# A change to a kernel

A Trainium2 kernel in raw Bass. Each change is traced through the code before it is run; then its result is given, and at the end why.

## The inputs

From the reference program:

~~~python
D_MODEL = 1024
BATCH = 1
SEQ = 512
DEPTH = 2
MIX_WIDTH = 2 * D_MODEL
HEAD_DIM = 64
BLOCK = 128
SWA_HEADS = (MIX_WIDTH // 4) // HEAD_DIM
SWA_KV_HEADS = SWA_HEADS // 4
SWA_WINDOW = 128
FOX_HEADS = (MIX_WIDTH // 4) // HEAD_DIM
SSM_HEAD_DIM = 64
SSM_HEADS = (MIX_WIDTH // 2) // SSM_HEAD_DIM
SSM_GROUPS = 2
SSM_STATE = 128
SSM_CONV = 4
SSM_CHUNK = 128
MEM_TOKENS = 256
MEM_HEADS = 4
MEM_HEAD_DIM = D_MODEL // MEM_HEADS
ROPE_THETA = 10000.0
EPS = 1e-6
NEG_INF = -1e30
SWA_W = SWA_HEADS * HEAD_DIM
SWA_KV_W = SWA_KV_HEADS * HEAD_DIM
FOX_W = FOX_HEADS * HEAD_DIM
SSM_W = SSM_HEADS * SSM_HEAD_DIM
SSM_BC_W = SSM_GROUPS * SSM_STATE
SSM_CONV_W = SSM_W + 2 * SSM_BC_W
IN_SPLITS = (SWA_W, SWA_KV_W, SWA_KV_W, SWA_W,
             FOX_W, FOX_W, FOX_W, FOX_HEADS, FOX_W,
             SSM_W, SSM_CONV_W, SSM_HEADS)
IN_W = SWA_W + 2 * SWA_KV_W + SWA_W + 4 * FOX_W + FOX_HEADS + SSM_W + SSM_CONV_W + SSM_HEADS
GRID_W = 64
CTX_LEN = 256
NA_HEADS = 6
def setup_inputs(seed=0):
    out = dict(first_inputs(seed))
    for name, value in second_inputs(seed + 1).items():
        if name != "x":
            out[name + "_2"] = value
    return out
def setup_inputs(seed=0):
    import zlib
    import numpy as np
    out = dict(_drawn_inputs(seed))
    spreads = {}
    factors = {'swa_sinks': 8.0,
     'ssm_norm_w': 2.934,
     'norm_xq_w': 8.0,
     'norm_mem_w': 8.0,
     'ctx_2': 2.879,
     'na_q_norm_2': 8.0,
     'na_k_norm_2': 8.0,
     'na_rpb_2': 6.704,
     'hg_norm_2': 2.961}
    for name, (base, spread) in spreads.items():
        noise = np.random.default_rng([zlib.crc32(name.encode()), seed]).standard_normal(out[name].shape)
        drawn = base * np.exp(spread * noise) if base else spread * noise
        out[name] = jnp.asarray(drawn.astype(out[name].dtype))
    for name, factor in factors.items():
        out[name] = (out[name] * factor).astype(out[name].dtype)
    return out
~~~

## The kernel

This version passes the check below. Parts that the changes do not touch are left out, as marked.

~~~python
import concourse.bass as bass
from concourse import mybir
from contextlib import ExitStack
import numpy as np
P = 128
D_MODEL, SEQ, DEPTH, MEM, CTX = 1024, 512, 2, 256, 256
KT = D_MODEL // P
ALL = SEQ + CTX
HD = 64
EPS = 1e-6
NEG = -1e30
GRID, NA_COLS, RPB_ROWS = 64, 16, 15
# ... lines 13 to 35 left out
def build(nc, names, out):
# ... lines 37 to 40 left out
    with ctx:
# ... lines 42 to 60 left out
        acc_o = sb("acc_o", ALL)
# ... lines 62 to 66 left out
        banks = [ctx.enter_context(nc.psum_tensor(f"bank{i}", [P, 512], f32)) for i in range(8)]
# ... lines 68 to 74 left out
        def sem(name):
            return ctx.enter_context(nc.semaphore(name))
        w_loaded = [sem(f"w_loaded{i}") for i in range(RING + 12)]
        tokens_turned = sem("tokens_turned")
        tokens_stored = sem("tokens_stored")
        slots_ready = sem("slots_ready")
        rows_in = [sem(f"rows_in{n}") for n in range(3)]
        w_turn = sem("w_turn")
        x_in = [sem(f"x_in{i}") for i in range(4)]
        first_consts_in = sem("first_consts_in")
        params_in = sem("params_in")
        rest_in = sem("rest_in")
        out_done = sem("out_done")
        ctx_in = sem("ctx_in")
        table_in = sem("table_in")
        table_room = sem("table_room")
        cond_ready = sem("cond_ready")
        mod_rows_ready = sem("mod_rows_ready")
        one_hot_ready = sem("one_hot_ready")
        gather_read = sem("gather_read")
        zeros_made = sem("zeros_made")
        zeros_stored = sem("zeros_stored")
        rows_scaled = sem("rows_scaled")
        rows_added = sem("rows_added")
        sums_in = sem("sums_in")
        quarters_ready = sem("quarters_ready")
        one_hot_read = sem("one_hot_read")
        scaled_ready = sem("scaled_ready")
        gates_ready = sem("gates_ready")
        inputs_read = sem("inputs_read")
        differences_ready = sem("differences_ready")
        keys_read = sem("keys_read")
        key_exp_ready = sem("key_exp_ready")
        levels_read = sem("levels_read")
        sums_zeroed = sem("sums_zeroed")
        state_ready = sem("state_ready")
        product_done = sem("product_done")
        result_ready = sem("result_ready")
        full_for_act, full_for_dve = sem("full_for_act"), sem("full_for_dve")
        freed_by_act, freed_by_dve = sem("freed_by_act"), sem("freed_by_dve")
        act_step, dve_step = sem("act_step"), sem("dve_step")
        squares_ready = sem("squares_ready")
        root_ready = sem("root_ready")
        head_ready = sem("head_ready")
        conv_full = sem("conv_full")
        conv_freed = sem("conv_freed")
        operand_ready = sem("operand_ready")
        max_ready = sem("max_ready")
        exp_ready = sem("exp_ready")
        prob_ready = sem("prob_ready")
        act_input = sem("act_input")
        act_output = sem("act_output")
        raw_ready = sem("raw_ready")
        head_done = sem("head_done")
        memory_read = sem("memory_read")
        UNITS = {"swa": 10, "fox": 17, "ssm": 20, "mod": 48, "out1": 16, "mem": 32,
                 "na": 15, "hgrn": 15, "out2": 8, "moe": 1 + N_EXPERTS * EXPERT_UNITS}
        PHASES = list(UNITS)
        ORDER = [(1, l, p) for l in range(DEPTH) for p in PHASES[:6]] + [(2, l, p) for l in range(DEPTH) for p in PHASES[6:]]
        OUT_ROOM, TOKEN_ROOM, INPUT_ROOM = range(RING, RING + 6), range(RING + 6, RING + 8), range(RING + 8, RING + 12)
        def room(slot):
            if slot < RING:
# ... lines 137 to 164 left out
        class Engine:
# ... lines 166 to 170 left out
            def notify(self, s):
                self.done[s.name] = self.done.get(s.name, 0) + 1
                self.eng.sem_inc(s, 1)
            def link(self, ins, s=None, wait=True):
                s = s or self.step
                self.done[s.name] = self.done.get(s.name, 0) + 1
                ins.then_inc(s, 1)
                if wait:
                    self.eng.wait_ge(s, self.done[s.name])
# ... lines 180 to 344 left out
        N_CH = ALL // P
        FLOW = ([4, 5, 0, 1, 2, 3], [5, 4, 3, 2, 1, 0])
        PASSES = [(p, d) for p in range(HG_PAIRS) for d in range(2)]
        def chunk_ends(p, d):
            return hg_a[d][:, p, :].rearrange("p (c n) -> p c n", c=N_CH)[:, :, P - 1 if d == 0 else 0]
# ... lines 350 to 352 left out
        def key_difference(eng, i):
            p, d = PASSES[i]
            by = lambda v: v.rearrange("p (c n) -> p c n", c=N_CH)
            ends = chunk_ends(p, d).rearrange("p (c n) -> p c n", n=1).to_broadcast([P, N_CH, P])
# ... lines 357 to 378 left out
        def wanted(l, chunk):
            return need_ctx(l) or chunk < T // P
# ... lines 381 to 432 left out
        hidden_t = [v.rearrange("p (k s) -> p k s", k=4) for v in (rstd[:, 0:512], flat(12032, 512), acc_o[:, 0:512])]
# ... lines 434 to 458 left out
        def pe_second(pe, me, claim, freed, all_read, mm, weights, project, project_tokens, quarter_squares, add_quarters, attention, unit):
            def project2(b, src, reader="act", fresh=False, parts=range(2)):
# ... lines 461 to 463 left out
                for s in parts:
# ... lines 465 to 470 left out
                    ins.then_inc(full_for_act if reader == "act" else full_for_dve, 1)
            def tokens2(b, src, grid=None):
# ... lines 473 to 475 left out
                for j in range(6):
# ... lines 477 to 482 left out
                    if j in (3, 5):
                        ins.then_inc(full_for_act, 1)
# ... lines 485 to 493 left out
            def hgrn(l):
                def head_sums(p):
                    pe.wait_ge(squares_ready, me.nth(squares_ready))
                    for s in parts_of(l):
                        claim(4 + s, "act")
                        mm(banks[4 + s][:, 0:(T, CTX)[s]], cst(C_HEADS), head_norm_at(l)[p][0][:, SPANS[s]], True,
                           True).then_inc(full_for_act, 1)
                for i, (p, d) in enumerate(PASSES):
                    scaled = level_sets(l)[i % 2]
                    pe.wait_ge(operand_ready, me.nth(operand_ready))
                    for s in range(2):
# ... lines 505 to 508 left out
                        ins.then_inc(full_for_act, 1)
# ... lines 510 to 512 left out
                    for ci in range(N_CH + 1):
                        if ci < N_CH:
                            c = FLOW[d][ci]
                            cs = slice(c * P, (c + 1) * P)
                            if wanted(l, c):
                                for n in range(8):
                                    for hh in range(2):
                                        r, b = slice(hh * 64, hh * 64 + 64), 2 * hh + n // 4
                                        if n % 4 == 0:
                                            claim(b, "product")
                                            made[c, hh, n // 4] = freed["product"]
                                        a, bb = ((scaled[n][r, cs], scaled[n][r, cs]) if n < 7 else
                                                 (hg_z[r, 3 * d + p, cs], hg_q[r, p, cs]))
                                        ins = mm(banks[b][:, n % 4 * P:(n % 4 + 1) * P], a, bb, True, True)
                                        if n % 4 == 3:
                                            ins.then_inc(full_for_dve, 1)
                                        if len(made) == 1:
                                            ins.then_inc(keys_read, 1)
                        if ci < N_CH - 1:
                            if ci == 0:
                                pe.wait_ge(freed_by_act, keys_by_token)
                            claim(6 + ci % 2, "state")
                            for hh in range(2):
                                of = slice(hh * HD, hh * HD + HD)
                                ins = mm(banks[6 + ci % 2][of, 0:HD], k_tok[:, c * P + hh * HD:c * P + hh * HD + HD],
                                         hg_v[:, c, p * P + hh * HD:p * P + hh * HD + HD], True, True)
                            ins.then_inc(full_for_dve, 1)
                        if ci == 0 and i in (2, 4):
                            head_sums(p - 1)
                        if ci >= 1:
                            c = FLOW[d][ci - 1]
                            cs = slice(c * P, (c + 1) * P)
                            b = 4 + (ci - 1) % 2
                            if not wanted(l, c):
# ... lines 547 to 553 stand in the diff
                            for n in range(4):
                                for hh in range(2):
                                    of = slice(hh * HD, hh * HD + HD)
                                    if n == 0:
                                        if ci >= 2:
                                            mm(banks[b][of, 0:P], states[(ci - 1) % 2][of, :], q_exp[of, cs], True, False)
                                        pe.wait_ge(product_done, made[c, hh, 1])
                                    ins = mm(banks[b][of, 0:P], hg_v[:, c, p * P + hh * 64:p * P + hh * 64 + 64],
# ... lines 562 to 568 stand in the diff
                w = weights()
                for s in range(1 + both):
                    claim(s, "act")
                    for k in range(KT):
                        tile_ready()
                        of = slice(32 * (k % 4), 32 * (k % 4) + 32)
                        ins = mm(banks[s][of, 0:(T, CTX)[s]], w[:, k, 0:32], h[:, k, SPANS[s]], k < 4, k >= 4)
                        if s == 0 and k == 0:
                            ins.then_inc(w_turn, 1)
                    ins.then_inc(full_for_act, 1)
                parts_read = freed["act"]
                def turn_tokens(groups):
                    for n in groups:
                        b, j, g = 4 + n % 4, n // 2, n % 2
                        claim(b, "act")
                        for k in range(4):
                            ins = nc.tensor.transpose(banks[b][:, k * P:(k + 1) * P], h[:, 4 * g + k, j * P:(j + 1) * P],
                                                      ident)
                        ins.then_inc(full_for_act, 1)
                turn_tokens(range(2))
                pe.wait_ge(freed_by_act, parts_read)
                claim(2, "dve")
                for j in range(n_tok):
                    ins = mm(banks[2][:, j * 16:j * 16 + 16], logit_parts[:, j * P:(j + 1) * P], cst(C_EXPERTS, 16), True, True)
                ins.then_inc(full_for_dve, 1)
                turn_tokens(range(2, 6))
                pe.wait_ge(operand_ready, me.nth(operand_ready))
                for s in range(1 + both):
# ... lines 597 to 601 left out
                    ins.then_inc(full_for_dve, 1)
# ... lines 603 to 609 left out
                ins.then_inc(full_for_dve, 1)
                all_read("act")
                def slot_tokens():
# ... lines 613 to 619 left out
                    ins.then_inc(full_for_dve, 1)
                def turn_rows():
                    at["rows"] = at.get("rows", 0) + 1
                    for n in range(2 * (2 + both)):
# ... lines 624 to 630 left out
                        ins.then_inc(full_for_act, 1)
                    return freed["act"]
                def transpose_one_hots(q):
                    for n in [*(n for n, _ in spread_of(both, q)), *[2] * both]:
# ... lines 635 to 638 left out
                        ins.then_inc(full_for_act, 1)
                def scatter(q, written):
                    for f in range(KT):
# ... lines 642 to 647 left out
                        ins.then_inc(full_for_dve, 1)
                        yield
                def expert_pass(what, operand, rounds, reader, between=None):
                    base = first_bank[what]
                    groups = slot_groups(both)
                    for r in range(rounds):
                        w = []
                        for g, (bank, wide, members) in enumerate(groups):
                            if r == 0:
                                claim(base + bank, None)
                            while len(w) <= members[-1]:
                                w.append(weights(2))
                            for kk in range(2):
                                for n, e in enumerate(members):
                                    k = 2 * r + kk
                                    ins = mm(banks[base + bank][wide * n:wide * n + wide, :], operand(e, k, wide),
                                             w[e][:, kk, :], k == 0, k == 2 * rounds - 1)
                                    if n == 0 and kk == 0 and (g == 0 or bank == 1):
                                        ins.then_inc(w_turn, 1 if g == 0 else 2)
                                    elif n == 0 and kk == 1 and bank == 1:
                                        ins.then_inc(w_turn, 1)
                            if r == rounds - 1:
                                ins.then_inc(full_for_act if reader == "act" else full_for_dve, 1)
                                claim(base + bank, reader)
# ... lines 672 to 683 left out
                def transpose_hidden():
                    for n, (m, _, _) in enumerate(slot_groups(both)):
# ... lines 686 to 690 left out
                        ins.then_inc(full_for_act, 1)
# ... lines 692 to 728 left out
                for f in range(KT):
# ... lines 730 to 736 left out
                    ins.then_inc(full_for_dve, 1)
                pe.wait_ge(sums_in, 16)
                for f in range(KT):
# ... lines 740 to 746 left out
                    ins.then_inc(full_for_dve, 1)
            def second_layer(l):
                norms()
                def head_sum(n):
                    pe.wait_ge(squares_ready, me.nth(squares_ready))
                    for s in head_parts(l, n):
                        claim(4 + s, "act")
                        mm(banks[4 + s][:, 0:(T, CTX)[s]], cst(C_HEADS), head_sq[n][:, SPANS[s]], True,
                           True).then_inc(full_for_act, 1)
                def rotation(n):
                    pe.wait_ge(head_ready, me.nth(head_ready))
                    for s in head_parts(l, n):
                        claim(6 + s, "dve")
                        mm(banks[6 + s][:, 0:(T, CTX)[s]], cst(C_ROT2), (na_q if n < 3 else na_k)[:, n % 3, SPANS[s]],
                           True, True).then_inc(full_for_dve, 1)
# ... lines 762 to 809 left out
        def act_second(act, me, A, bank_full, evacuate, squares, quarters, deviations, logs, attention):
            def await_input():
                act.wait_ge(act_input, me.nth(act_input))
            def norms(l, shift, both=True, fresh=True):
# ... lines 814 to 825 left out
                for s in range(1 + both):
                    for k in range(KT):
                        await_input()
                        o = h[:, k, SPANS[s]]
                        if s == both and k == KT - 1:
                            me.link(A(o, o, ACT.Identity, bias=modc(l, shift, k, s)))
                            me.notify(operand_ready)
                        else:
                            me.link(A(o, o, ACT.Identity, bias=modc(l, shift, k, s)), operand_ready, wait=False)
            def evacuate2(b, dst, func=ACT.Copy, parts=range(2), **kw):
                for s in parts:
                    evacuate(dst[:, SPANS[s]], banks[b + s][:, 0:(T, CTX)[s]], func, **kw)
            def evacuate_tokens(b, dst, n):
                for s in range(2):
                    m = (4, 2)[s]
                    evacuate(dst[:, 4 * s:4 * s + m, n * P:(n + 1) * P],
# ... lines 842 to 847 left out
                    me.link(A(lbv[:, 6:12], lbv[:, 6:12], ACT.Ln, bias=1.0))
                act.wait_ge(freed_by_act, me.done["freed_by_act"])
                e = hg_a[d][:, :, :]
                me.link(A(e, hg_z[:, 3 * d:3 * d + 3, :], ACT.Abs))
                me.link(A(e, e, ACT.Exp, scale=-1.0))
                me.link(A(e, e, ACT.Ln, bias=1.0), act_output, wait=False)
            def gate_keys(d):
                await_input()
                k = hg_z[:, 3 * d:3 * d + 3, :]
                me.link(A(k, k, ACT.Exp), act_output, wait=False)
                for n in range(3):
                    await_input()
                    e = hg_tmp[(3 * d + n) % 4]
                    me.link(A(e, e, ACT.Abs))
                    me.link(A(e, e, ACT.Exp, scale=-1.0))
                    me.link(A(e, e, ACT.Ln, bias=1.0), act_output, wait=False)
            def exponentials(l, i):
                w = slice(0, width(l))
                def difference():
                    if i == 0:
                        await_input()
                    else:
                        act.wait_ge(differences_ready, me.nth(differences_ready))
                difference()
                me.link(A(k_exp, k_exp, ACT.Exp), key_exp_ready if i else act_output, wait=False)
                for n in range(7):
# ... lines 874 to 879 stand in the diff
                    me.link(A(head_norm_at(l)[p][0][:, w], acc_o[:, w], ACT.Square), squares_ready, wait=False)
                def head_deviations(p):
                    o = head_norm_at(l)[p][1]
                    for s in parts_of(l):
                        bank_full()
                        me.link(A(o[:, SPANS[s]], banks[4 + s][:, 0:(T, CTX)[s]], ACT.Ln, scale=1.0 / HD, bias=EPS),
                                freed_by_act, wait=s == parts_of(l)[-1])
                    me.link(A(o[:, w], o[:, w], ACT.Exp, scale=-0.5), root_ready, wait=False)
                for i, (p, d) in enumerate(PASSES):
                    if i > 0:
                        await_input()
                    if i in (2, 4):
                        head_squares(p - 1)
                    me.link(A(q_exp[:, w], hg_a[d][:, p, w], ACT.Exp), wait=False)
                    me.link(A(last_dec, chunk_ends(p, d), ACT.Exp), act_output, wait=False)
                    for s in range(2):
                        m = (4, 2)[s]
                        evacuate(k_tok[:, 4 * s * P:(4 * s + m) * P], banks[4 + s][:, 0:m * P])
                    if i in (2, 4):
                        head_deviations(p - 1)
                    if i + 1 < len(PASSES):
                        exponentials(l, i + 1)
                await_input()
                head_squares(HG_PAIRS - 1)
                head_deviations(HG_PAIRS - 1)
            def experts(both):
                n_tok = 6 if both else 4
                for s in range(1 + both):
                    evacuate(logit_parts[:, SPANS[s]], banks[s][:, 0:(T, CTX)[s]])
                for n in range(2 * n_tok):
# ... lines 910 to 913 left out
                    evacuate(h_tok[:, j, g * 512:(g + 1) * 512], banks[4 + n % 4][:, :])
                    if g:
                        act.wait_ge(freed_by_act, me.done["freed_by_act"])
                        me.notify(tokens_turned)
                def gathered_out(q):
                    for n in range(6 if both else 4):
                        bank_full()
                        g = slice(4 * (n % 2), 4 * (n % 2) + 4)
                        bank = banks[6 + n % 2][:, :]
                        if n < 4:
                            me.link(A(gathered[q % 2][n // 2][:, :, g, 0:CAP].rearrange("p e k s -> p k e s"),
                                      bank.rearrange("p (k e s) -> p k e s", k=4, e=2), ACT.Copy), freed_by_act, wait=False)
                        else:
                            quad = bank.rearrange("p (k e s) -> p k e s", k=4, e=4)
# ... lines 928 to 931 left out
                    me.notify(gather_read)
                def gate_out(q):
                    for m, _, _ in slot_groups(both):
                        bank_full()
                        me.link(A(hidden[m], banks[first_bank["gate", q] + m][:, :], ACT.Silu), freed_by_act)
                        me.notify(act_output)
                def hidden_out():
                    for n, (m, _, _) in enumerate(slot_groups(both)):
                        evacuate(hidden_t[m], banks[6 + n % 2][:, :].rearrange("p (k s) -> p k s", k=4))
                def spread_out(q):
                    for n, o in spread_of(both, q):
                        evacuate(o, banks[6 + n][:, :])
                    if both:
                        evacuate(spread_c[q], banks[6][:, 0:CTX])
                    me.notify(one_hot_read)
                def down_out(q, half):
                    cols = slice(half * 512, half * 512 + 512)
                    for m, _, _ in slot_groups(both):
                        o = out_c[:, q, cols] if m == 2 else out_e[:, 2 * q + m, cols]
                        evacuate(o, banks[first_bank[f"down{half}", q] + m][:, :])
# ... lines 952 to 954 left out
                for q in range(N_QUADS):
# ... lines 956 to 963 left out
                    if both and q + 1 < N_QUADS:
                        act.wait_ge(freed_by_act, me.done["freed_by_act"])
                        me.notify(rows_scaled)
            def second_layer(l):
                logs()
                norms(l, 0, True, l == 0)
                def head_deviations(n):
                    w = slice(0, width(l) if n < 3 else ALL)
                    for s in head_parts(l, n):
                        bank_full()
# ... lines 974 to 1009 left out
                me.notify(inputs_read)
# ... lines 1011 to 1022 left out
        def dve_second(dve, me, V, bank_full, await_, norm, attention):
# ... lines 1024 to 1032 left out
            def add_gated(l, gate, order, both):
                for n in range(KT):
                    for s in range(1 + both):
                        bank_full()
                        o = x[:, n, SPANS[s]]
                        me.link(V.scalar_tensor_tensor(out=o, in0=banks[order(n) + s][:, 0:(T, CTX)[s]],
                                                       scalar=modc(l, gate, n, s), in1=o, op0=ALU.mult, op1=ALU.add),
                                freed_by_dve)
                    if n % 2:
                        me.notify(act_input)
            def conv(l):
                z, at = conv_in, (1, T + 3)
                me.link(V.memset(z, 0.0))
                for n in range(6):
                    for s in parts_of(l):
                        bank = banks[7][:, 0:(T, CTX)[s]]
                        zz = z[:, at[s]:at[s] + (T, CTX)[s]]
                        await_(conv_full)
                        if n % 3 == 0:
                            me.link(V.tensor_copy(zz, bank), conv_freed)
                        elif n % 3 == 1:
                            me.link(V.tensor_tensor(zz, zz, bank, ALU.mult), conv_freed)
                        else:
# ... lines 1056 to 1064 left out
                            me.link(V.tensor_tensor(o, o, bank, ALU.mult), conv_freed)
                        yield
            def head_norms(l):
# ... lines 1068 to 1075 left out
                for n in range(6):
                    for s in head_parts(l, n):
                        t = (na_q if n < 3 else na_k)[:, n % 3, SPANS[s]]
                        tmp, turned = acc_o[:, SPANS[s]], rstd[:, SPANS[s]]
                        bank_full()
                        bank = banks[6 + s][:, 0:(T, CTX)[s]]
                        if n < 3:
                            me.link(V.scalar_tensor_tensor(out=tmp, in0=bank, scalar=HD ** -0.5, in1=sin[:, SPANS[s]],
                                                           op0=ALU.mult, op1=ALU.mult), freed_by_dve)
                            me.link(V.scalar_tensor_tensor(out=turned, in0=t, scalar=HD ** -0.5, in1=cos[:, SPANS[s]],
                                                           op0=ALU.mult, op1=ALU.mult))
                        else:
                            me.link(V.tensor_tensor(tmp, bank, sin[:, SPANS[s]], ALU.mult), freed_by_dve)
# ... lines 1089 to 1094 left out
                me.notify(operand_ready)
            def gates(l):
# ... lines 1097 to 1100 left out
                me.notify(act_input)
# ... lines 1102 to 1110 left out
                for d in range(2):
# ... lines 1112 to 1123 left out
                    for n in range(3):
# ... lines 1125 to 1128 left out
                        for c in range(N_CH):
# ... lines 1130 to 1134 left out
                me.notify(gates_ready)
            def hgrn(l):
# ... lines 1137 to 1150 left out
                def normed(p):
                    await_(root_ready)
                    me.link(V.scalar_tensor_tensor(out=acc_o[:, w], in0=acc_o[:, w], scalar=par2(l, B_HGN),
                                                   in1=head_norm_at(l)[p][1][:, w], op0=ALU.mult, op1=ALU.mult))
                    me.link(V.tensor_tensor(mix[:, 3 + p, w], mix[:, 3 + p, w], acc_o[:, w], ALU.mult))
# ... lines 1156 to 1162 left out
                for i, (p, d) in enumerate(PASSES):
# ... lines 1164 to 1167 left out
                    for ci in range(N_CH + 1):
                        here = ci < N_CH and wanted(l, FLOW[d][ci])
                        def product(k):
                            hh, half = k % 2, k // 2
                            if half:
                                dve.wait_ge(product_done, me.done[product_done.name] - 1)
                            me.link(V.copy_predicated(level_sums[d][(ci + 1) % 2][:, hh * 512:(hh + 1) * 512],
                                                      masks[:, half * 512:(half + 1) * 512],
                                                      banks[2 * hh + half][:, :]), product_done, wait=False)
                        if here:
                            for k in range(3):
                                bank_full()
                                product(k)
                            fourth_full = me.nth(full_for_dve)
                        last_full, state_full = state_full, me.nth(full_for_dve) if ci < N_CH - 1 else None
                        if last_full:
                            c = FLOW[d][ci - 1]
                            dve.wait_ge(full_for_dve, last_full)
                            of_chunk = banks[6 + (ci - 1) % 2][:, 0:HD]
                            if ci == 1:
                                me.link(V.tensor_copy(states[1], of_chunk), state_ready)
                            else:
                                me.link(V.scalar_tensor_tensor(out=states[ci % 2], in0=states[(ci - 1) % 2],
                                                               scalar=last_dec[:, c:c + 1], in1=of_chunk, op0=ALU.mult,
                                                               op1=ALU.add), state_ready)
                        if here and ci == 0:
                            dve.wait_ge(full_for_dve, fourth_full)
                            product(3)
                        if ci == 0:
                            await_(act_output)
                            me.link(V.tensor_tensor(q_exp[:, w], q_exp[:, w], hg_q[:, p, w], ALU.mult))
                            if i in (2, 4):
                                normed(p - 1)
# ... lines 1201 to 1210 stand in the diff
                            product(3)
                        if ci >= 1 and i + 1 < len(PASSES):
                            level(i + 1, ci - 1)
                            if ci == N_CH:
                                level(i + 1, ci)
                    me.notify(act_input)
                normed(HG_PAIRS - 1)
                me.notify(operand_ready)
            def choose(both):
                me.link(V.memset(left, -1.0))
                bank_full()
                n_tok = 6 if both else 4
                v3 = lambda v: v.rearrange("p (j e) -> p j e", j=6)[:, 0:n_tok, :]
                b3 = lambda v: v[:, 0:n_tok].rearrange("p (j e) -> p j e", e=1).to_broadcast([P, n_tok, 16])
                me.link(V.reduce_max(row_max[:, 0:n_tok], v3(banks[2][:, 0:96]), AX.X))
                me.link(V.tensor_tensor(v3(aff), v3(banks[2][:, 0:96]), b3(row_max), ALU.subtract), freed_by_dve)
                me.notify(act_input)
                await_(act_output)
                me.link(V.reduce_sum(row_sum[:, 0:n_tok], v3(aff), AX.X))
                me.link(V.reciprocal(row_sum[:, 0:n_tok], row_sum[:, 0:n_tok]))
                me.link(V.tensor_tensor(v3(aff), v3(aff), b3(row_sum), ALU.mult), operand_ready)
                for s in range(1 + both):
                    rows = CTX_ROWS if s else slice(0, 16)
                    bank_full()
                    me.link(V.tensor_copy(left[rows, 0:(T, CTX)[s]], banks[s][rows, 0:(T, CTX)[s]]), freed_by_dve)
                for n in range(CAP // 8):
# ... lines 1237 to 1243 left out
                bank_full()
                me.link(V.tensor_copy(rank_tok[:, 0:n_tok * 16], banks[2][:, 0:n_tok * 16]), freed_by_dve)
# ... lines 1246 to 1253 left out
            def chosen_tokens(q, both):
                n = 2 + both
                bank_full()
                found = banks[6][:, 0:5 * n].rearrange("p (n v) -> p n v", v=5)
                me.link(V.tensor_copy(slot_tok[:, 3 * q:3 * q + n].rearrange("p (n v) -> p n v", v=1), found[:, :, 0:1]))
                me.notify(slots_ready)
# ... lines 1260 to 1267 left out
                me.notify(freed_by_dve)
            def experts(l, both):
# ... lines 1270 to 1275 left out
                def scattered(q):
                    for f in range(KT):
                        bank_full()
                        o = x[:, f, 0:T]
                        me.link(V.scalar_tensor_tensor(out=o, in0=banks[2 + 3 * (f % 2)][:, :], scalar=modc(l, 5, f, 0),
                                                       in1=o, op0=ALU.mult, op1=ALU.add), freed_by_dve)
                        if q == N_QUADS - 1:
                            me.notify(result_ready)
                        yield
                earlier = iter(())
                for q in range(N_QUADS):
# ... lines 1287 to 1290 left out
                    for m, _, _ in slot_groups(both):
                        await_(act_output)
                        bank_full()
                        me.link(V.scalar_tensor_tensor(out=hidden[m], in0=hidden[m], scalar=slot_val[:, 3 * q + m:3 * q + m + 1],
                                                       in1=banks[first_bank["up", q] + m][:, :], op0=ALU.mult, op1=ALU.mult),
                                freed_by_dve)
                        me.notify(operand_ready)
# ... lines 1298 to 1309 left out
                if both:
                    for s in (1, 0):
                        for n in range(KT):
                            bank_full()
                            o = x[:, n, SPANS[s]]
                            me.link(V.scalar_tensor_tensor(out=o, in0=banks[2 * (n % 2) + s][:, 0:(T, CTX)[s]],
                                                           scalar=modc(l, 5, n, s), in1=o, op0=ALU.mult, op1=ALU.add),
                                    freed_by_dve)
                            if s == 0 and n % 2:
                                me.notify(act_input)
            def second_layer(l):
                me.notify(table_room)
# ... lines 1322 to 1403 left out
        def _(pe):
# ... lines 1405 to 1407 left out
            free_sem = {"act": freed_by_act, "dve": freed_by_dve, "exp": exp_ready, "raw": raw_ready, "state": state_ready, "product": product_done, "conv": conv_freed}
            full_sem = {"act": full_for_act, "dve": full_for_dve}
            unit = [0]
            def claim(b, freer):
                if b in last_reader:
                    pe.wait_ge(*last_reader.pop(b))
                if freer is None:
                    return
                freed[freer] += 1
                last_reader[b] = (free_sem[freer], freed[freer])
# ... lines 1418 to 1451 left out
            def quarter_squares(b, tile, n):
# ... lines 1453 to 1458 left out
                ins.then_inc(full_for_act, 1)
            def add_quarters(b, n, at=0):
                pe.wait_ge(quarters_ready, me.nth(quarters_ready))
                claim(b, None)
                mm(banks[b][:, 0:n], cst(C_ONES), quarter_sums[:, at:at + n], True, True).then_inc(full_for_act, 1)
            def in_pieces(n_units, per, rhs, lhs=None, token_major=()):
                for n in range(n_units):
# ... lines 1466 to 1468 left out
                    for piece in range(per):
# ... lines 1470 to 1481 left out
                        if piece == per - 1:
                            ins.then_inc(full_for_act, 1)
                            claim(b, "act")
                        yield
            def attention(units, scores_in, turned, beside=None, out_banks=(6, 7)):
# ... lines 1487 to 1489 left out
                for i in range(len(us) + 2):
                    if i < len(us):
# ... lines 1492 to 1497 left out
                        for n in range(len(u["subs"][0]["steps"])):
                            for sub in u["subs"]:
# ... lines 1500 to 1503 left out
                                if last:
                                    ins.then_inc(full_for_dve, 1)
                    if beside is not None:
                        next(beside, None)
                    if 1 <= i <= len(us):
                        u = us[i - 1]
                        nb = u["nk"] // P
                        for c in range(0, 2 * nb, 4):
# ... lines 1512 to 1521 left out
                            ins.then_inc(full_for_act, 1)
# ... lines 1523 to 1525 left out
                    if i >= 2:
# ... lines 1527 to 1538 left out
                        if u["closes"]:
                            ins.then_inc(full_for_dve, 1)
# ... lines 1541 to 1546 left out
            def first_layer(l):
# ... lines 1548 to 1552 left out
                for n in range(10):
                    if 2 <= n < 7:
                        pe.wait_ge(freed_by_act, projected[n - 2])
                        claim(4 + n % 2, "dve")
                        mm(banks[4 + n % 2][:, :], cst(C_ROT1), flat((n - 2) * T, T), True, True).then_inc(full_for_dve, 1)
# ... lines 1558 to 1579 left out
                ins.then_inc(full_for_dve, 1)
                pe.wait_ge(operand_ready, me.nth(operand_ready))
                for c in range(CHUNKS):
                    for g in range(2):
# ... lines 1584 to 1588 left out
                        ins.then_inc(full_for_dve, 1)
                for g in range(2):
# ... lines 1591 to 1594 left out
                    ins.then_inc(full_for_act, 1)
                for g in range(2):
# ... lines 1597 to 1601 left out
                    ins.then_inc(full_for_dve, 1)
                all_read("act")
                for c in range(CHUNKS - 1):
                    for g in range(2):
                        pe.wait_ge(operand_ready, me.nth(operand_ready))
                        claim(1 + g, "dve")
                        mm(banks[1 + g][:, :], b_tok[:, g * CHUNKS + c, :], xs_dec[:, (2 * c + g) % 2, :],
                           True, True).then_inc(full_for_dve, 1)
                def broadcast_sums(hh):
# ... lines 1611 to 1615 left out
                    mm(banks[b][:, :], one.to_broadcast([16, P]), acs[FD, :], True, True).then_inc(full_for_act, 1)
                def mod_unit(n):
# ... lines 1618 to 1629 left out
                    if n % 4 == 3:
                        ins.then_inc(full_for_act, 1)
                def add_mod_rows(q):
# ... lines 1633 to 1636 left out
                    if q == 2:
                        ins.then_inc(full_for_act, 1)
# ... lines 1639 to 1642 left out
                for t in range(HEADS // 2):
# ... lines 1644 to 1659 left out
                    ins.then_inc(full_for_dve, 1)
# ... lines 1661 to 1673 left out
                ins.then_inc(full_for_dve, 1)
# ... lines 1675 to 1700 left out
        def _(act):
            me = Engine(act, act_step)
            A = nc.scalar.activation
            def bank_full():
                act.wait_ge(full_for_act, me.nth(full_for_act))
            def evacuate(o, i, func=ACT.Copy, **kw):
                bank_full()
                me.link(A(o, i, func, **kw), freed_by_act, wait=False)
# ... lines 1709 to 1717 left out
            def quarters(b, n, at=0):
                bank_full()
                me.link(A(quarter_sums[:, at:at + n], banks[b][:, 0:n], ACT.Copy), freed_by_act)
                me.notify(quarters_ready)
            def deviations(b, o, copies):
                bank_full()
                me.link(A(o, banks[b][:, 0:o.shape[-1]], ACT.Ln, scale=1.0 / (D_MODEL * copies), bias=EPS))
                me.link(A(o, o, ACT.Exp, scale=-0.5), root_ready, wait=False)
            def attention(units, scores_in, turned, project_out=None, n_beside=0, per=1):
                us = list(units)
                turn = 0
                for i in range(len(us) + 1):
# ... lines 1730 to 1740 left out
                    if i >= 1:
                        u = us[i - 1]
                        nb = u["nk"] // P
                        for c in range(0, 2 * nb, 4):
# ... lines 1745 to 1747 left out
                            evacuate(turned(i - 1, c, m), banks[b][:, 0:m * P])
# ... lines 1749 to 1752 left out
            def fox_inputs(l, n):
                bank = banks[2 + n % 2]
                if n == 0:
                    bank_full()
                    me.link(A(gates[0:72, :], bank[0:72, :], ACT.Identity, bias=par1(l, A_GATE, rows=slice(0, 72))), freed_by_act)
# ... lines 1758 to 1761 left out
                elif n < 5:
                    evacuate(flat(3072 + (n - 1) * T, T), bank[:, :], scale=HD ** -0.5)
                elif n < 9:
                    evacuate(flat(5120 + (n - 5) * T, T), bank[:, :])
                elif n < 13:
                    evacuate(tiles(7168, 4, T)[:, :, (n - 9) * P:(n - 8) * P],
                             bank[:, :].rearrange("p (j n) -> p j n", j=4))
                else:
                    evacuate(y[:, n - 9, :], bank[:, :], ACT.Silu)
            def first_layer(l):
# ... lines 1772 to 1775 left out
                for n in range(10):
                    if n < 4:
                        evacuate(flat(n * T, T), banks[n % 4][:, :], scale=HD ** -0.5)
                    elif n < 6:
                        evacuate(flat(2048 + (n - 4) * T, T), banks[n % 4][:, :])
                    else:
                        evacuate(y[:, n - 6, :], banks[n % 4][:, :], ACT.Silu)
# ... lines 1783 to 1790 left out
                attention(fox_units(), scores_in, turned,
                          lambda n: evacuate(y[:, 8 + n, :], banks[2 + n % 2][:, :], ACT.Silu), 8, 2)
# ... lines 1793 to 1796 left out
                for n in range(12):
                    bank_full()
# ... lines 1799 to 1805 left out
                for g in range(2):
                    evacuate(b_tok[:, g * 4:g * 4 + 4, :], banks[g][:, :].rearrange("p (c n) -> p c n", c=4))
                act.wait_ge(act_input, me.nth(act_input))
                me.link(A(small[:, 192:320], small[:, 192:320], ACT.Exp), act_output, wait=False)
                def mod_rows_out(t):
                    for g in mod_groups_of(t):
                        bank_full()
                        me.link(A(mod_rows[g % 4], banks[2 + g % 2][:, :], ACT.Copy), freed_by_act)
                        me.notify(mod_rows_ready)
                for hh in range(HEADS):
                    bank_full()
# ... lines 1817 to 1822 left out
                bank_full()
                me.link(A(mod_sums, banks[7][:, :], ACT.Copy), freed_by_act)
                me.notify(mod_rows_ready)
# ... lines 1826 to 1834 left out
                for n in range(8):
                    evacuate(flat(4096 + n * MEM, MEM), banks[n % 4][:, 0:MEM])
                quarters(5, T)
                for n in range(8):
                    if n == 1:
                        deviations(5, rstd[:, 0:T], 32)
                    evacuate(tiles(6144, 2, D_MODEL)[:, :, n * P:(n + 1) * P],
                             banks[n % 4][:, 0:MEM].rearrange("p (j n) -> p j n", j=2))
                for n in range(8):
                    evacuate(flat(n * T, T), banks[n % 4][:, :], scale=(D_MODEL // 4) ** -0.5)
# ... lines 1845 to 1847 left out
            act_second(act, me, A, bank_full, evacuate, squares, quarters, deviations, logs, attention)
        @block.vector
        def _(dve):
            me = Engine(dve, dve_step)
            V = nc.vector
            def bank_full():
                dve.wait_ge(full_for_dve, me.nth(full_for_dve))
# ... lines 1855 to 1862 left out
            def attention(units, scores_in, between=None, beside=None, beside_at=(), out_banks=(6, 7)):
# ... lines 1864 to 1866 left out
                for i in range(len(us) + 2):
# ... lines 1868 to 1870 left out
                    if i < len(us):
                        u = us[i]
                        nk, j = u["nk"], 2 * (i % 2)
                        for s, sub in enumerate(u["subs"]):
                            bank_full()
                            m = nmax[:, j + s:j + s + 1]
                            if "local" in u:
                                at, found = u["local"], POS_BIG
                                if at:
                                    found = sinkp[:, j + s:j + s + 1]
                                    me.link(V.tensor_tensor_reduce(scores_in(i, s)[:, 0:at], banks[2 * s][:, 0:at], sub["mask"],
                                                                   -1.0, POS_BIG, ALU.add, ALU.min, found), freed_by_dve)
                                me.link(V.tensor_tensor_reduce(scores_in(i, s)[:, at:nk], banks[2 * s + 1][:, 0:CTX],
                                                               zero_col.to_broadcast([P, CTX]), -1.0, found, ALU.add, ALU.min,
                                                               m), freed_by_dve)
                                me.notify(max_ready)
                            elif "sink" in sub:
                                me.link(V.tensor_tensor_reduce(scores_in(i, s)[:, 0:nk], banks[s][:, 0:nk], sub["mask"], -1.0,
                                                               neg_sink[:, sub["sink"]:sub["sink"] + 1], ALU.add, ALU.min, m),
                                        freed_by_dve)
                                me.notify(max_ready)
# ... lines 1892 to 1905 left out
                    if i >= 2 and us[i - 2]["closes"]:
                        u = us[i - 2]
                        bank_full()
                        for n in range(u["slots"]):
                            bank = banks[out_banks[(out_n + n) % len(out_banks)]]
                            if u["gate"] is not None:
                                me.link(V.tensor_tensor(y[:, u["gate"], :], bank[:, :], y[:, u["gate"], :], ALU.mult),
                                        freed_by_dve)
                            else:
                                d = u["dest"][n]
                                src = u["source"](bank[:, :]) if "source" in u else bank[:, 0:d.shape[-1]]
                                me.link(V.tensor_copy(d, src), freed_by_dve)
# ... lines 1918 to 1922 left out
            def first_layer(l):
# ... lines 1924 to 1927 left out
                for n in range(5):
                    at = flat(n * T if n < 4 else 2048, T)
                    bank_full()
                    me.link(V.tensor_tensor(gtmp, banks[4 + n % 2][:, :], sin, ALU.mult), freed_by_dve)
                    me.link(V.tensor_tensor(at, at, cos, ALU.mult))
                    me.link(V.tensor_tensor(at, at, gtmp, ALU.add))
                me.notify(operand_ready)
# ... lines 1935 to 1963 left out
                me.notify(operand_ready)
# ... lines 1965 to 1967 left out
                me.notify(act_input)
# ... lines 1969 to 1982 left out
                me.notify(operand_ready)
                bank_full()
                me.link(V.tensor_copy(tok, banks[4][:, 0:192]), freed_by_dve)
# ... lines 1986 to 1992 left out
                for c in range(CHUNKS):
                    for g in range(2):
                        bank_full()
                        me.link(V.tensor_tensor(by_head(xs_tok[:, c, g * T:(g + 1) * T]), by_head(banks[(2 * c + g) % 4][:, :]),
                                                per_head(tok, c, g), ALU.mult), freed_by_dve, wait=False)
                lower = cst(C_LOWER).rearrange("p (a n) -> p a n", a=1).to_broadcast([P, 4, P])
                for g in range(2):
                    bank_full()
                    me.link(V.tensor_tensor(cbm[:, g, :].rearrange("p (c n) -> p c n", c=4),
                                            banks[(0, 3)[g]][:, :].rearrange("p (c n) -> p c n", c=4), lower,
                                            ALU.mult), freed_by_dve)
                await_(act_output)
                dve.wait_ge(freed_by_dve, me.done["freed_by_dve"])
# ... lines 2006 to 2011 left out
                for n in range(6):
                    c, g = n // 2, n % 2
                    bank_full()
                    s = prev[:, c, g * T:(g + 1) * T]
                    if c == 0:
                        me.link(V.tensor_copy(s, banks[1 + g][:, :]), freed_by_dve)
                    else:
                        me.link(V.tensor_tensor(by_head(s), by_head(prev[:, c - 1, g * T:(g + 1) * T]),
                                                per_head(chunk_decay, c, g), ALU.mult))
                        me.link(V.tensor_tensor(s, s, banks[1 + g][:, :], ALU.add), freed_by_dve)
                    if n + 2 < 6:
                        decayed(n + 2)
                def pair_out(t):
                    bank_full()
                    me.link(V.scalar_tensor_tensor(out=gtmp, in0=xbc[:, t, :], scalar=par1(l, A_SKIP + t),
                                                   in1=banks[4 + t % 2][:, :], op0=ALU.mult, op1=ALU.add), freed_by_dve)
# ... lines 2028 to 2043 left out
                me.notify(act_input)
                norm(y[:, 8:16, :], y[:, 8:16, :], lambda k: par1(l, A_SSM + k), slice(0, T))
                bank_full()
                by_unit = banks[4][:, :].rearrange("p (n j r) -> p j n r", n=4, j=4)
                for q in range(3):
                    me.link(V.tensor_tensor(modv[l][:, 32 * q:32 * q + 32].rearrange("p (j n s) -> p j n s", j=4, n=4),
                                            by_unit[:, :, :, 2 * q:2 * q + 2],
                                            par2(l, B_MOD + 16 * q, 16).rearrange("p (j n s) -> p j n s", j=4, n=4).to_broadcast(
                                                [P, 4, 4, 2]), ALU.add), freed_by_dve if q == 2 else None)
                def added(n):
                    bank_full()
                    me.link(V.tensor_tensor(x[:, n, 0:T], x[:, n, 0:T], banks[n % 4][:, :], ALU.add), freed_by_dve)
                    if n % 2:
                        me.notify(act_input)
# ... lines 2058 to 2060 left out
                me.notify(memory_read)
# ... lines 2062 to 2065 left out
                me.notify(operand_ready)
# ... lines 2067 to 2075 left out
            dve_second(dve, me, V, bank_full, await_, norm, attention)
# ... lines 2077 to 2248 left out
~~~

## The check

Each version is built for the chip and then run in the instruction-level simulator with its race detector on. The run must end, and the outputs must be finite and agree with the reference within bounds. A version can fail by a data race, a semaphore race, a deadlock, NaN or inf, wrong values, a read of memory that it has not written, or a refusal by the build. The simulator fills memory that was never written with NaN and refuses most reads of bytes that still belong to an earlier tile. The race detector takes semaphore waits and drains, with what follows from them, as order. Queue order serves between TensorE's matmuls and transposes, except in the row-tile case below; on another engine it does not order a compute instruction's write after an earlier compute instruction's read, whatever the distance. It also counts as data races, when nothing orders them, two engines on one PSUM bank and 32-partition quadrant, reads included; two matmuls from different row tiles of one tiling mode into one bank and quadrant; and two Pool instructions in which different Q7 cores both read or both write the same 16 partitions, the cores being counted from each operand's start partition. A wait on an engine's compute instruction covers its earlier compute instructions. Most reads of SBUF or PSUM bytes last written under another tensor's name are refused, padding included.

## Change 1, to the kernel above

~~~diff
--- before.py
+++ after.py
@@ -547,7 +547,7 @@
                                 if ci >= 2:
                                     me.nth(state_ready)
                                 continue
-                            claim(b, "dve")
+                            claim(b, "dve" if d else "act")
                             if ci >= 2:
                                 pe.wait_ge(state_ready, me.nth(state_ready))
                             at = level_sums[d][ci % 2]
@@ -562,7 +562,7 @@
                                              at[:, (4 * hh + n) * P:(4 * hh + n + 1) * P], ci == 1 and n == 0, n == 3)
                                     if ci == N_CH and hh == 0 and n == 0:
                                         ins.then_inc(levels_read, 1)
-                            ins.then_inc(full_for_dve, 1)
+                            ins.then_inc(full_for_dve if d else full_for_act, 1)
                 head_sums(HG_PAIRS - 1)
             def experts(both):
                 n_tok = 6 if both else 4
@@ -874,6 +874,9 @@
                     difference()
                     level = level_sets(l)[i % 2][n][:, w]
                     me.link(A(level, level, ACT.Exp), act_output, wait=False)
+                    if i % 2 and n < N_CH and wanted(l, FLOW[0][n]):
+                        c = FLOW[0][n]
+                        evacuate(acc_o[:, c * P:(c + 1) * P], banks[4 + n % 2][:, 0:P])
             def hgrn(l):
                 w = slice(0, width(l))
                 def head_squares(p):
@@ -1201,10 +1204,8 @@
                         if ci >= 1 and wanted(l, FLOW[d][ci - 1]):
                             c = FLOW[d][ci - 1]
                             o, bank = acc_o[:, c * P:(c + 1) * P], banks[4 + (ci - 1) % 2][:, 0:P]
-                            bank_full()
-                            if d == 0:
-                                me.link(V.tensor_copy(o, bank), freed_by_dve)
-                            else:
+                            if d:
+                                bank_full()
                                 me.link(V.tensor_tensor(o, o, bank, ALU.add), freed_by_dve)
                         if here and ci > 0:
                             dve.wait_ge(full_for_dve, fourth_full)
~~~

### Trace

1. Hunks in order.
 - PE output claim: `claim(b, "dve" if d else "act")` on banks 4 and 5; touches the counts behind `freed_by_act` and `freed_by_dve`.
 - PE output increment: `full_for_dve if d else full_for_act`.
 - ACT `exponentials(l, i)`: for odd `i`, after level n, evacuates bank `4 + n % 2` into the acc_o chunk `FLOW[0][n]`.
 - DVE: the d = 0 `bank_full()` and `tensor_copy` go; the d = 1 add stays.

2. Which pass does the new evacuation serve? `PASSES` alternates d, so odd i has d = 1. ACT calls `exponentials(l, i + 1)` inside pass i, so the calls with 1, 3, 5 run in passes 0, 2, 4, all d = 0. `exponentials(l, 0)` evacuates nothing. PE gives a full_for_act output only in those passes.

3. Chunk and bank. PE at ci handles `c = FLOW[d][ci - 1]` in `b = 4 + (ci - 1) % 2`. With n = ci - 1 this is `FLOW[0][n]` in bank 4 + n % 2. With context, n = 0..5 gives chunks 4,5,0,1,2,3 in banks 4,5,4,5,4,5. Without context, n = 0 and 1 are skipped on both sides by `wanted`; four remain, n = 2..5. Level n = 6 is excluded by `n < N_CH`. The operand is PSUM to SBUF, [128,128], by an ACT Copy, which the engine can do.

4. Order of full_for_act in pass 2. PE: two key transposes into banks 4 and 5, `head_sums(p - 1)` at ci == 0 (one or two), then outputs at ci = 1..6. ACT: two `evacuate(k_tok...)`, `head_deviations(p - 1)`, then the exponentials with six evacuations. The order and the counts agree. In pass 0 the head part is absent on both sides; in pass 1 there are only the transposes. After pass 5 come the last head sums. Each new "act" claim has one `freed_by_act` from `evacuate`, in the same order. `keys_by_token` belongs to the key transposes, ahead of the outputs, so `pe.wait_ge(freed_by_act, keys_by_token)` keeps its meaning.

5. Order of full_for_dve. In a d = 0 iteration PE now gives four product increments and one state increment. DVE takes three `bank_full()`, `fourth_full`, then `state_full = me.nth(...)`, and no output wait. The counts stay level; in d = 1 the output is sixth on both sides as before.

6. Bank reuse. PE at ci = 3 claims bank 4 and waits for ACT's evacuation of n = 0; at ci = 4 bank 5 waits for n = 1. The pass 1 transposes claim banks 4 and 5 and wait for n = 4 and 5. In d = 1 the reader is DVE, behind the same claim chain. ACT and DVE thus never meet on one bank: DVE's first output read follows a PE write that waited for ACT.

7. Does ACT writing acc_o overtake DVE's `normed(p - 1)` in pass 2, which reads and writes acc_o? Of DVE's work in this pass, PE's ci = 1 output needs only product_done of chunk 4, and `product(3)` at ci == 0 stands ahead of `normed` on DVE. So full_for_act alone does not order it. ACT, however, runs `difference()` for level 0 first. That is the second differences_ready of the pass, the first being k_exp's. DVE calls `level(i + 1, ci - 1)` only at ci >= 1, after `normed`, whose links wait. The body of `level` is left out, but ACT's level Exp works on its result and `difference()` is the wait ahead of it. On the printed lines the write follows `normed`.

8. ACT's own read: `head_squares(p - 1)` reads acc_o with `wait=False`, then ACT writes acc_o later. Queue order would not serve. The squares increment squares_ready, PE waits for it in `head_sums`, then increments full_for_act, and `head_deviations` waits with `bank_full()`. The read is complete before any evacuation. In pass 0 the earlier acc_o user shown is DVE's `head_norms`, long before level 0 of pass 1; step 7's wait covers it.

9. Does the d = 1 add see ACT's data? DVE at ci == 0 does `await_(act_output)`, the one from `last_dec`. On ACT it stands after all six evacuations of the former pass, and a wait on an engine's compute instruction covers its earlier compute instructions. The add at ci >= 1 comes after it. If the awaited count is one of pass i + 1's, as the use of `last_dec` and q_exp demands, the read is ordered. In the other direction, the next ACT write of acc_o in pass 2 follows `await_input()`, notified at the end of DVE's pass 1.

10. Waits lost with the removed block. DVE's `bank_full()` used to show that PE had read `states`, `level_sums` and `q_exp`.
 - `states`: DVE at ci writes `states[ci % 2]`, last read by PE's output at ci - 1. `last_full` is PE's state increment at ci - 1, issued before that output, so it is not enough. For d = 0, DVE first takes three `bank_full()` for the products of ci when `here` holds; PE issues those after the output at ci - 1, and the Trainium skill's TensorE page says matmuls complete in program order. With context `here` is true for ci = 0..5. Without it, ci = 2..5 are true and ci = 1 has no earlier output in this pass. At ci = 6 there is no state write, as `state_full` was None at ci = 5.
 - Into the following d = 1 pass: states[1], read at ci = 6, is rewritten at ci = 1 after a state increment PE issued in the new pass, later than that output. Closed.
 - `level_sums[0][(ci + 1) % 2]` at ci was read by PE at ci - 1; the product waits of ci cover it. The two directions have separate buffers.

11. `q_exp`: ACT rewrites it at the start of pass 1 after `await_input()`. DVE no longer takes a `bank_full()` of its own for PE's ci = 6 output, which reads q_exp, ahead of that notify. ACT itself has waited on full_for_act for n = 5 (chunk 3, always wanted), and that increment sits on the last matmul of the output. Closed by ACT's own `bank_full`. DVE's multiply into q_exp follows act_output.

12. Is there a cycle? ACT at n waits for level n (DVE at ci = n + 1) and for PE's output at ci = n + 1. PE's output needs product_done of chunk n, given by DVE at ci = n, state_ready from DVE at ci = n + 1 or before, and the bank freed by ACT at n - 2. DVE at ci needs products that PE issues after its output ci - 1, which needs ACT at n = ci - 4. Its state step precedes its level step. Every edge points to an earlier trip or to an earlier step of the same trip. Even if the unseen `level` waited for ACT's earlier level Exp, that Exp lies behind evacuation n - 1 at most, which PE can give by then. `normed` at ci == 0 waits for root_ready, which ACT gives before the exponentials. No cycle.

13. `product` waits `me.done - 1` on product_done, so it never used the copy's wait. Copied values are the same fp32 sums. `evacuate`, `wanted`, `FLOW` and `acc_o` are in scope of `exponentials`, which is given `l`.

14. Weighing: no fault was found. The riskiest new access is ACT's acc_o write for n = 0 in passes 2 and 4 against `normed`; `difference()` ahead of it closes it, with the body of `level` unseen. Next is the `states` rewrite, closed by the three product waits. The forecast is that the version passes.

Verdict before the run: it passes the check (chance of passing: 85 in 100).

### Result

The version failed with a data race.

~~~text
RaceCondition: Single-core race (core 0)
WRITE(acc_o) without proper synchronization with prior op READ(acc_o) which is DVE instruction #1624, but this WRITE is only synchronized with DVE instructions through #1621.
Prior Instruction I-21247 : DVE TensorTensor wait:S[dve_step]>=640 out=[dt.float32@y_sb_set+2304:[[8192, 128], [1, 768]]] in=[dt.float32@y_sb_set+2304:[[8192, 128], [1, 768]], dt.float32@acc_o_set:[[768, 128], [1, 768]]] op=AluOpType.mult  update:S[dve_step]++1
Current Instruction I-16878 : ACT Activation wait:S[full_for_act]>=433 out=[dt.float32@acc_o_set+512:[[768, 128], [1, 128]]] in=[dt.float32@bank4_set:[[512, 128], [1, 128]], 0, 1, 0] func=ActivationFunctionType.Copy  update:S[freed_by_act]++1
~~~

## Trying a fix

The prior op, DVE #1624, is the mix multiply in `normed(p - 1)`, which reads all of `acc_o`. The current op is the added ACT `evacuate` of bank 4, chunk 4 (element 512), at n = 0. ACT knows DVE only through #1621. Counting back, #1623 is the first `normed` op, #1622 the `q_exp` multiply and #1621 `product(3)`, which PE's first output awaits. So `difference()` adds no DVE order after `normed`; `differences_ready` is likely raised by another engine. Replacing the d = 0 `tensor_copy` by this evacuation lost DVE's own order. The repair must carry `normed`'s completion to ACT in passes 2 and 4. A notify after `normed`, awaited before the first evacuation, keeps the `act_input` sequence aligned.

~~~diff
--- before.py
+++ after.py
@@ -875,4 +875,6 @@
                     level = level_sets(l)[i % 2][n][:, w]
                     me.link(A(level, level, ACT.Exp), act_output, wait=False)
+                    if n == 0 and i in (3, 5):
+                        await_input()
                     if i % 2 and n < N_CH and wanted(l, FLOW[0][n]):
                         c = FLOW[0][n]
@@ -1202,4 +1204,5 @@
                             if i in (2, 4):
                                 normed(p - 1)
+                                me.notify(act_input)
                         if ci >= 1 and wanted(l, FLOW[d][ci - 1]):
                             c = FLOW[d][ci - 1]
~~~

The last `normed` link waits for its step, so the notify follows the read of `acc_o`, and every evacuation in passes 2 and 4 follows the new wait. Each such pass gains one notify and one wait, between the two pass-end ones on both engines. `normed` needs `root_ready`, given before the exponentials, so no cycle arises. The remaining risk is another race that this one hid, or a left-out user of `act_input`; both look small. Chance of passing: 88 in 100.

The patched version passed the check.

The run confirms that the notify after `normed(p - 1)` orders the evacuations and that the `act_input` sequence stays matched; nothing was run on a chip. The lines that raise `differences_ready` are left out, so that another engine raises it is inferred and stays likely only. The patch cures the fault and keeps the change whole. Without context the first evacuation is at n = 2, yet ACT already waits at n = 0, which is earlier than the fault requires. The printed lines show no other place to mend.

## Why change 1 failed

The message gives the rule: a write must be synchronized with the earlier read it overwrites, and a wait on an instruction covers, of that engine's own queue, only what stands up to that instruction. Before the change, the copy stood on DVE behind `normed`, whose links wait. A chip is exposed too: the Trainium skill's architecture page calls unsynced concurrent access to the same memory a real hazard. An early copy would replace values `normed` still needs (not run).

The trace in hindsight. Step 7 asked the right question and closed it wrongly: "DVE calls `level(i + 1, ci - 1)` only at ci >= 1, after `normed`". It assumed that this call produces the `differences_ready` that ACT awaits. The printed code points the other way: each level Exp on ACT increments `act_output`, seven per set, and DVE calls `level` seven times in each pass but the last, six plus one, so `level` is likely ACT's consumer. `key_difference(eng, i)` takes an engine, and `difference()` turns to `await_input()` only for i == 0. The step had itself found that `full_for_act` does not order the write, and then rested on a body that was left out.

Step 8 borrowed that wait for pass 0. There, ACT's output wait reaches DVE through `product_done`, after `head_norms`, and no `normed` intervenes; the patched version adds no wait there and passed. Step 12's edge from ACT back to DVE's level is likely reversed too; its alternative covers the true direction. Step 14 repeated the false closure.

To carry over. When a copy moves from one engine to another, list what the old engine's own order and waits gave against other users of the destination, and find for each a wait that carries the same order, directly or through another engine. Identify which engine increments the awaited semaphore, and after which instruction, before relying on it.
